# A change to a kernel

A Trainium2 kernel in raw Bass. Each change is traced through the code before it is run; then its result is given, and at the end why.

## The inputs

From the reference program:

~~~python
D_MODEL = 1024
BATCH = 1
SEQ = 512
DEPTH = 1
DEC_BATCH = 1
DEC_SEQ = 32
PAST_LEN = 256
CHUNK = 64
Q_BLOCK = 128
HEAD_DIM = 64
N_HEADS_A = 8
N_HEADS_B = 8
WIDTH_A = N_HEADS_A * HEAD_DIM
WIDTH_B = N_HEADS_B * HEAD_DIM
IDX_HEADS = 8
IDX_DIM = 64
TOPK_MAX = 256
ROPE_THETA = 500000.0
EPS = 1e-6
NEG_INF = -1e30
D_IN = 4 * WIDTH_A + IDX_HEADS * IDX_DIM + IDX_DIM + IDX_HEADS + 4 * WIDTH_B + 2 * D_MODEL
kernel_name = "dsa_stickbreaking_gated_hybrid_step"
_drawn_inputs = setup_inputs
def setup_inputs(seed: int = 0) -> dict:
    key = jax.random.key(seed)
    ks = jax.random.split(key, 16)
    nrm = lambda k, shape, scale: jax.random.normal(k, shape, jnp.float32) * scale
    return {
        "x_prompt": nrm(ks[0], (BATCH, SEQ, D_MODEL), 1.0),
        "x_sample": nrm(ks[1], (DEC_BATCH, DEC_SEQ, D_MODEL), 1.0),
        "cache_a_k": nrm(ks[2], (DEPTH, DEC_BATCH, PAST_LEN, N_HEADS_A, HEAD_DIM), 1.0),
        "cache_a_v": nrm(ks[3], (DEPTH, DEC_BATCH, PAST_LEN, N_HEADS_A, HEAD_DIM), 1.0),
        "cache_idx_k": nrm(ks[4], (DEPTH, DEC_BATCH, PAST_LEN, IDX_DIM), 1.0),
        "cache_b_k": nrm(ks[5], (DEPTH, DEC_BATCH, PAST_LEN, N_HEADS_B, HEAD_DIM), 1.0),
        "cache_b_v": nrm(ks[6], (DEPTH, DEC_BATCH, PAST_LEN, N_HEADS_B, HEAD_DIM), 1.0),
        "norm_g": 1.0 + nrm(ks[7], (DEPTH, D_MODEL), 0.02),
        "w_in": nrm(ks[8], (DEPTH, D_MODEL, D_IN), D_MODEL ** -0.5),
        "q_norm_g": 1.0 + nrm(ks[9], (DEPTH, HEAD_DIM), 0.02),
        "k_norm_g": 1.0 + nrm(ks[10], (DEPTH, HEAD_DIM), 0.02),
        "idx_k_norm_g": 1.0 + nrm(ks[11], (DEPTH, IDX_DIM), 0.02),
        "w_a_out": nrm(ks[12], (DEPTH, WIDTH_A, D_MODEL), WIDTH_A ** -0.5),
        "w_b_out": nrm(ks[13], (DEPTH, WIDTH_B, D_MODEL), WIDTH_B ** -0.5),
        "w_o": nrm(ks[14], (DEPTH, D_MODEL, D_MODEL), D_MODEL ** -0.5),
    }
def setup_inputs(seed=0):
    import zlib
    import numpy as np
    out = dict(_drawn_inputs(seed))
    spreads = {}
    factors = {'cache_b_k': 3.033, 'norm_g': 2.844, 'q_norm_g': 8.0, 'idx_k_norm_g': 2.759}
    for name, (base, spread) in spreads.items():
        noise = np.random.default_rng([zlib.crc32(name.encode()), seed]).standard_normal(out[name].shape)
        drawn = base * np.exp(spread * noise) if base else spread * noise
        out[name] = __import__('jax').numpy.asarray(drawn.astype(out[name].dtype))
    for name, factor in factors.items():
        out[name] = (out[name] * factor).astype(out[name].dtype)
    return out
~~~

## The kernel

This version passes the check below. Parts that the changes do not touch are left out, as marked.

~~~python
from contextlib import ExitStack
import numpy as np
import concourse.bass as bass
from concourse import mybir
F32 = mybir.dt.float32
F32R = mybir.dt.float32r
BF16 = mybir.dt.bfloat16
ALU = mybir.AluOpType
ACT = mybir.ActivationFunctionType
AX = mybir.AxisListType
P = 128
D = 1024
KC = D // P
SEQ, DEC, PAST = 512, 32, 256
NT = SEQ + DEC
HALF_NT = NT // 2
H, HD = 8, 64
PAIRS = H // 2
W = H * HD
# ... lines 20 to 25 left out
EPS = 1e-6
NEG = -1e30
TAKEN = -3e38
# ... lines 29 to 34 stand in the diff
WI = KI + HD
QB = WI + H
# ... lines 37 to 42 left out
PACK = 1280
# ... lines 44 to 48 left out
U = {name: i for i, (name, _) in enumerate(UNITS)}
# ... lines 50 to 53 left out
GROUPS = []
FIRST_GROUP, LAST_GROUP = {}, {}
for _u in range(N_PROJ):
    _kind = UNITS[_u][1]
    FIRST_GROUP[_u] = len(GROUPS)
# ... lines 59 to 62 left out
    else:
        GROUPS += [(_u, (f, h)) for f in range(UC // P) for h in range(2)]
# ... lines 65 to 71 stand in the diff
    return KC * KW if kind == "kw" else 2 * EC * P if kind == "mix" else KC * UC
def raw_count(u):
    return sum(32 if UNITS[v][1] in ("gate", "mix") else 16 for v in range(u % 2, u + 1, 2))
# ... lines 75 to 81 left out
ITEMS = ([("iq", p) for p in range(PAIRS)] + [("iqs", 0), ("ik", 0), ("ikx", 0)]
         + [("bk", p) for p in range(PAIRS)] + [("bkx", p) for p in range(PAIRS)]
         + [("ak", p) for p in range(PAIRS)] + [("akx", p) for p in range(PAIRS)]
         + [("aq", p) for p in range(PAIRS)] + [("aqs", 0)])
# ... lines 86 to 96 stand in the diff
def n_keys(b):
    return SKEYS if b == "s" else P * (b + 1)
def build(nc, x_prompt, x_sample, cache_a_k, cache_a_v, cache_idx_k, cache_b_k, cache_b_v, norm_g, w_in,
# ... lines 100 to 102 left out
    with ExitStack() as ctx:
# ... lines 104 to 106 left out
        def sb(name, cols, dt=F32):
            at = place[0]
            place[0] += (4 * cols + 31) // 32 * 32
            return sb_at(name, cols, dt, at)
        def sem(name):
            return ctx.enter_context(nc.semaphore(name))
        xhi = sb("xhi", KC * NT, F32R)[:, :].rearrange("p (c n) -> p c n", c=KC)
        xlo = sb("xlo", KC * NT, F32R)[:, :].rearrange("p (c n) -> p c n", c=KC)
# ... lines 115 to 124 left out
        tm = sb("tm", 5 * D)[:, :].rearrange("p (t n) -> p t n", t=5)
        at_wk = place[0]
        wk = sb("wk", 5 * PACK)[:, :].rearrange("p (s n) -> p s n", s=5)
# ... lines 128 to 132 left out
        square = sb("square", W)[:, :]
# ... lines 134 to 141 left out
        rope = sb("rope", 5 * 32)[:, :].rearrange("p (t n) -> p t n", t=5)
        gk = sb("gk", 3 * HD)[:, :].rearrange("p (a n) -> p a n", a=3)
# ... lines 144 to 150 stand in the diff
        top = sb("top", 4 * 8)[:, :].rearrange("p (b n) -> p b n", b=4)
        mx = sb("mx", 8)[:, :]
# ... lines 153 to 167 left out
        PS = ctx.enter_context(nc.psum_tensor("PS", [P, 8 * 512], F32))
        ps = PS[:, :].rearrange("p (b n) -> p b n", b=8)
# ... lines 170 to 175 stand in the diff
        cache_ak_in = sem("cache_ak_in")
        cache_av_in = sem("cache_av_in")
# ... lines 178 to 187 left out
        x_hi = sem("x_hi")
        x_lo = sem("x_lo")
        x_st, m_st, y_low = sem("x_st"), sem("m_st"), sem("y_low")
        sample_rows = sem("sample_rows")
        group_done = sem("group_done")
        group_out = sem("group_out")
# ... lines 194 to 198 left out
        item_done = sem("item_done")
        item_act = sem("item_act")
        item_dve = sem("item_dve")
# ... lines 202 to 207 left out
        nk_ss, nk_rs, k_rows = (sem(n) for n in ("nk_ss", "nk_rs", "k_rows"))
        nq_ss, nq_rs, q_rows = (sem(n) for n in ("nq_ss", "nq_rs", "q_rows"))
# ... lines 210 to 217 left out
        st_ki, st_kb, st_vb, st_ka, st_va, st_y = (sem(n) for n in ("st_ki", "st_kb", "st_vb", "st_ka", "st_va", "st_y"))
# ... lines 219 to 233 left out
        xp = x_prompt.rearrange("b (t p) d -> p (b t) d", p=P)
        xs = x_sample.rearrange("b s d -> (b s) d")
# ... lines 236 to 240 left out
        cstage_b = wk[:, 4, 256:1280].rearrange("p (t n) -> p t n", t=2)
        cstage_a = cstage_b
# ... lines 243 to 256 stand in the diff
                name, kind = UNITS[uu]
                dst, ready = wview(raw, uu), raw_ready[uu % 2]
                if kind in ("tm", "fm"):
                    c = COL[name[:2]] + UC * int(name[2])
                    sp.dma_start(dst, wi_v[:, :, c:c + UC]).then_inc(ready, 16)
                elif kind == "kw":
                    sp.dma_start(dst, wi_v[:, :, KI:KI + KW]).then_inc(ready, 16)
                elif kind == "gate":
                    c = P * int(name[4:])
                    sp.dma_start(dst[:, :, 0:P], wi_v[:, :, GA + c:GA + c + P]).then_inc(ready, 16)
                    sp.dma_start(dst[:, :, P:UC], wi_v[:, :, GB + c:GB + c + P]).then_inc(ready, 16)
                elif kind == "mix":
                    c = P * int(name[3:])
                    sp.dma_start(dst[:, 0:EC, :], wa_v[:, :, c:c + P]).then_inc(ready, 16)
                    sp.dma_start(dst[:, EC:2 * EC, :], wb_v[:, :, c:c + P]).then_inc(ready, 16)
# ... lines 272 to 280 stand in the diff
            sp.dma_start(vals[:, 4:6, :], cached(cache_b_v)).then_inc(cache_bv_in, 16)
# ... lines 282 to 284 left out
            sp.dma_start(rows_p(new_idx_k_p), tm[:, 0:4, W:W + HD]).then_inc(st_ki, 16)
            sp.dma_start(rows_s(new_idx_k_s), tm[0:DEC, 4, W:W + HD]).then_inc(st_ki, 16)
            load_unit(U["kb1"])
            sp.wait_ge(group_out, LAST_GROUP[U["vb1"]] + 1)
# ... lines 289 to 293 left out
            sp.wait_ge(group_out, LAST_GROUP[U["kb1"]] + 1)
            sp.wait_ge(sample_rows, sample_units("kb1"))
            sp.dma_start(rows_p(new_b_k_p), tm[:, 0:4, 0:W]).then_inc(st_kb, 16)
            sp.dma_start(rows_s(new_b_k_s), tm[0:DEC, 4, 0:W]).then_inc(st_kb, 16)
# ... lines 298 to 314 left out
            for uu in range(U["ub0"], len(UNITS)):
                load_unit(uu)
                if UNITS[uu][0] == "out1":
                    sp.wait_ge(mix_done, D // P)
                    sp.dma_start(res[:, 0:4, :], xp).then_inc(res_in, 16)
                    sp.dma_start(res[0:DEC, 4, :], xs).then_inc(res_in, 16)
            yp = y_prompt.rearrange("b (t p) d -> p (b t) d", p=P)
            ys = y_sample.rearrange("b s d -> (b s) d")
            for g in range(20):
                o, t = divmod(g, 5)
                sp.wait_ge(y_out, g + 1)
                dst, n = (yp[:, t, :], P) if t < 4 else (ys, DEC)
                sp.dma_start(dst[:, UC * o:UC * o + UC], res[0:n, t, UC * o:UC * o + UC]).then_inc(st_y, 16)
# ... lines 328 to 331 left out
        def _(pe):
# ... lines 333 to 335 left out
            for t, (t0, n) in enumerate(TILES):
# ... lines 337 to 339 left out
                for c in range(KC):
# ... lines 341 to 353 stand in the diff
                if UNITS[uu][1] == "tm" and part == 4:
                    pe.wait_ge(x_st, 1)
                    for c in range(KC):
                        for b in range(2):
                            mm = pe.matmul(bank[0:2 * DEC, 0:UC], xst[:, c, :], wview(wpart[b], uu)[:, c, :],
                                           start=(c + b == 0), stop=(c + b == KC))
                    mm.then_inc(group_done, 1)
                    return
                k = 0
                for c in range(KC):
                    for a, b in PASSES:
                        w = wview(wpart[b], uu)[:, c, :]
                        if UNITS[uu][1] == "tm":
                            t0, n = TILES[part]
                            out, lhsT, rhs = bank[0:n, 0:UC], xpart[a][:, c, t0:t0 + n], w
                        else:
                            f, h = part
                            m = KW if UNITS[uu][1] == "kw" else P
                            out, lhsT = bank[0:m, 0:HALF_NT], w[:, P * f:P * f + m]
                            rhs = xpart[a][:, c, HALF_NT * h:HALF_NT * (h + 1)]
                        mm = pe.matmul(out, lhsT, rhs, start=(k == 0), stop=(k == 23))
                        k += 1
                mm.then_inc(group_done, 1)
            def unit(name):
                for g in range(FIRST_GROUP[U[name]], LAST_GROUP[U[name]] + 1):
                    group(g)
            unit("kw")
            group(FIRST_GROUP[U["qi0"]])
            pe.wait_ge(group_out, LAST_GROUP[U["kw"]] + 1)
# ... lines 383 to 385 left out
            for g in range(FIRST_GROUP[U["qi0"]] + 1, LAST_GROUP[U["qi0"]] + 1):
                group(g)
            unit("qi1")
# ... lines 389 to 401 stand in the diff
                        last = pe.transpose(bank[:, P * t:P * t + P], tm[:, t, src[kind]:src[kind] + P], ident)
# ... lines 403 to 419 left out
            pe.wait_ge(item_act, by_act(I_ITEMS.stop))
            pe.wait_ge(item_dve, by_dve(I_ITEMS.stop))
# ... lines 422 to 512 left out
                last.then_inc(done, 1)
# ... lines 514 to 522 stand in the diff
                    cumulate(s - 1)
# ... lines 524 to 543 stand in the diff
                    for i in (3, 2, 0, 1):
# ... lines 545 to 569 left out
            g = FIRST_GROUP[U["ua0"]]
# ... lines 571 to 576 stand in the diff
                if 1 <= s <= 9:
# ... lines 578 to 584 left out
            pe.wait_ge(group_out, len(GROUPS))
# ... lines 586 to 618 left out
            def out_group(g, chunks):
                o, t = divmod(g, 5)
                uu = N_PROJ + 2 * (D // P) + o
                t0, n = TILES[t]
# ... lines 623 to 650 left out
        def _(act):
            chain = [0]
            def link(ins):
                chain[0] += 1
                ins.then_inc(act_chain, 1)
                act.wait_ge(act_chain, chain[0])
            def w_high(uu):
                act.wait_ge(raw_ready[uu % 2], raw_count(uu))
                if uu >= 2:
                    v = uu - 2
                    if v < N_PROJ:
                        act.wait_ge(group_done, LAST_GROUP[v] + 1)
                    elif UNITS[v][1] == "gate":
                        act.wait_ge(gates_done, (v - N_PROJ) // 2 + 1)
                    elif UNITS[v][1] == "mix":
                        act.wait_ge(mix_done, (v - N_PROJ) // 2 + 1)
                    else:
                        act.wait_ge(y_done, 5 * (v - N_PROJ - 2 * (D // P) + 1))
                n = unit_cols(uu)
                act.activation(whi[:, uu % 2, 0:n], raw[:, uu % 2, 0:n], ACT.Copy).then_inc(w_hi, 1)
            for t, (t0, n) in enumerate(TILES):
                act.wait_ge(x_in[t], 16)
                if t >= 1:
                    act.wait_ge(x_sq, t)
                act.activation(wk[0:n, 2, 0:D], tm[0:n, t, :], ACT.Square, accum_out=xss[0:n, t:t + 1]).then_inc(x_sq, 1)
# ... lines 676 to 682 stand in the diff
                uu, part = GROUPS[g]
                name = UNITS[uu][0]
                act.wait_ge(group_done, g + 1)
                bank = ps[:, BANK[g], :]
                if name[:2] == "kw":
                    ins = act.activation(wk[0:KW, 3, HALF_NT * part[1]:HALF_NT * (part[1] + 1)], bank[0:KW, 0:HALF_NT], ACT.Copy)
                elif name[:2] == "qb":
                    f, h = part
                    p = 2 * int(name[2]) + f
                    c1 = min(HALF_NT * (h + 1), SEQ) - HALF_NT * h
                    for r, hh in ((0, 2 * p), (HD, 2 * p + 1)):
                        ins = act.activation(qT[r:r + HD, hh, HALF_NT * h:HALF_NT * h + c1], bank[r:r + HD, 0:c1],
                                             ACT.Copy, scale=HD ** -0.5)
                        if c1 < HALF_NT:
                            ins = act.activation(qS[r:r + HD, hh, :], bank[r:r + HD, c1:HALF_NT], ACT.Copy, scale=HD ** -0.5)
                else:
                    t, (t0, n) = part, TILES[part]
                    c = UC * int(name[2])
                    if name[0] == "v":
                        dst = vals[0:n, t if t < 4 else 6, c:c + UC]
                    else:
                        c += W if name[:2] == "ka" else 0
                        dst = tm[0:n, t, c:c + UC]
                    if g == FIRST_GROUP[U["va0"]]:
                        act.wait_ge(st_vb, 32)
                    if g == FIRST_GROUP[U["qa0"]]:
                        act.wait_ge(st_kb, 32)
                    if g == FIRST_GROUP[U["ka0"]]:
                        act.wait_ge(st_ki, 32)
                    ins = act.activation(dst, bank[0:n, 0:UC], ACT.Copy)
                    if t == 4:
                        k = sample_units(name)
                        if k >= 2:
                            act.wait_ge(sample_rows, k - 1)
                        ins = act.activation(low_part[0:DEC, :], bank[DEC:2 * DEC, 0:UC], ACT.Copy)
                ins.then_inc(group_out, 1)
                if g == LAST_GROUP[uu] and high:
                    w_high(uu + 2)
            def evacuate_unit(name, first=0, high=True):
# ... lines 722 to 734 stand in the diff
                if kind in ("iqs", "aqs"):
                    v = bank[:, 0:PAIRS * DEC].rearrange("p (c n) -> p c n", c=PAIRS)
# ... lines 737 to 746 left out
            act.activation(tm[0:DEC, 4, W:W + KW], v[0:DEC, 4, :], ACT.Copy).then_inc(kw_out, 1)
# ... lines 748 to 763 left out
            evacuate_unit("kb1")
            evacuate_unit("qb0", high=False)
# ... lines 766 to 772 stand in the diff
                    act.wait_ge(l_done, s)
# ... lines 774 to 785 left out
            def weights(s):
# ... lines 787 to 790 left out
                for n, c, w in ([(P, 0, PACK)] if s < H else [(P, 0, 512), (DEC, 512, 256)]):
                    last = act.activation(wk[0:n, 3 + s % 2, c:c + w], flat[0:n, base + c:base + c + w], ACT.Exp)
                last.then_inc(a_done, 1)
# ... lines 794 to 811 stand in the diff
                    act.wait_ge(p_done, s)
                pr = wk[:, s % 2, :]
# ... lines 814 to 818 left out
            def turned(s):
# ... lines 820 to 822 left out
                dst = wk[:, 2 + s % 2, :]
# ... lines 824 to 830 left out
            g = FIRST_GROUP[U["ua0"]]
# ... lines 832 to 837 stand in the diff
                    if s == 0:
                        act.wait_ge(st_ka, 32)
                    u_tile, bank = u_group(g + 1)
                    act.wait_ge(group_done, g + 2)
                    act.activation(u_tile, bank, ACT.Copy).then_inc(group_out, 1)
# ... lines 843 to 867 left out
            for o in range(D // UC):
# ... lines 869 to 874 left out
                act.activation(low_part[0:DEC, :], ps[DEC:2 * DEC, g % 8, 0:UC], ACT.Copy).then_inc(y_low, 1)
        @block.vector
        def _(dve):
            chain = [0]
            def link(ins):
                chain[0] += 1
                ins.then_inc(dve_chain, 1)
                dve.wait_ge(dve_chain, chain[0])
            def w_low(uu):
                dve.wait_ge(w_hi, uu + 1)
# ... lines 885 to 904 stand in the diff
                n, T, nh = x.shape[0], x.shape[1], x.shape[2]
# ... lines 906 to 913 left out
            def heads(n, t0, t1, c, nh):
                return tm[0:n, t0:t1, c:c + HD * nh].rearrange("p t (h d) -> p t h d", h=nh)
# ... lines 916 to 929 left out
            dve.wait_ge(group_out, LAST_GROUP[U["qi1"]] + 1)
# ... lines 931 to 933 left out
            for c in range(2):
                dve.tensor_copy(tm[:, 0:4, 5 * P + HD * c:5 * P + HD * c + HD], tm[:, 0:4, W:W + HD])
# ... lines 936 to 946 stand in the diff
                elif kind in ("iqs", "aqs"):
                    v = bank[:, 0:PAIRS * DEC].rearrange("p (c n) -> p c n", c=PAIRS)
# ... lines 949 to 954 left out
                last.then_inc(item_dve, 1)
# ... lines 956 to 963 left out
            for n, (h, b) in enumerate(DOTS):
# ... lines 965 to 967 left out
                if h == 0:
                    dve.tensor_scalar(scores(b), r, w, None, ALU.mult).then_inc(acc_done, 1)
# ... lines 970 to 1005 left out
                item(n)
# ... lines 1007 to 1029 stand in the diff
                dve.sem_inc(rows, 1)
            def spans(s):
# ... lines 1032 to 1045 left out
            def weighed(s, done, out, c):
                dve.wait_ge(done, s + 1)
                if s < H:
                    dve.tensor_copy(oT[:, c + s // 2, 0:SEQ], ps[:, 6, :]).then_inc(out, 1)
                else:
                    dve.tensor_copy(oT[:, c:c + PAIRS, SEQ:NT],
# ... lines 1052 to 1091 stand in the diff
                    dve.wait_ge(pt_done, s - 1)
                if s >= 1:
# ... lines 1094 to 1106 left out
                dve.tensor_scalar(nmx[:, 0:k], mx[:, 0:k], -1.0, None, ALU.mult).then_inc(mx_done, 1)
# ... lines 1108 to 1116 left out
            for s in range(11):
                if s < 9:
                    masked(s)
                if s < H:
                    if s == 0:
                        dve.wait_ge(st_ka, 32)
                    u_tile, bank = u_group(g)
                    dve.wait_ge(group_done, g + 1)
# ... lines 1125 to 1130 stand in the diff
                    g += 2
                if s >= 2 and (s % 2 or s - 2 == H):
                    weighed(s - 2, av_done, av_out, 0)
            for k in range(4):
# ... lines 1135 to 1137 left out
                dve.tensor_tensor(oT[:, c:c + 2, :], oT[:, c:c + 2, :], sgu[:, c:c + 2, :], ALU.mult).then_inc(os_done, 1)
            for k in range(4):
                c = (4, 6, 0, 2)[k]
                dve.wait_ge(o_hi, k + 1)
                dve.tensor_tensor(olo[:, c:c + 2, :], oT[:, c:c + 2, :], ohi[:, c:c + 2, :].bitcast(F32),
                                  ALU.subtract).then_inc(o_lo, 1)
# ... lines 1144 to 1159 left out
            for g in range(20):
# ... lines 1161 to 1164 left out
                ins = dve.tensor_tensor(v, v, ps[0:n, g % 8, 0:UC], ALU.add)
                if t == 4:
                    dve.wait_ge(y_low, o + 1)
                    link(ins)
                    ins = dve.tensor_tensor(v, v, low_part[0:DEC, :], ALU.add)
# ... lines 1170 to 1173 left out
        def _(pool):
            chain = [0]
            def link(ins):
                chain[0] += 1
                ins.then_inc(pool_chain, 1)
                pool.wait_ge(pool_chain, chain[0])
# ... lines 1180 to 1199 stand in the diff
            pool.wait_ge(const_ready, 5)
# ... lines 1201 to 1203 left out
            link(pool.memset(later, NEG))
            link(pool.affine_select(later, later, [[-1, P]], ALU.is_ge, 0.0, base=0, channel_multiplier=1))
# ... lines 1206 to 1212 stand in the diff
                c = UC * int(name[2])
                if name[0] == "v":
                    dst = vals[0:DEC, 6, c:c + UC]
                else:
                    c += W if name[:2] == "ka" else 0
                    dst = tm[0:DEC, 4, c:c + UC]
                pool.tensor_tensor(dst, dst, low_part[0:DEC, :], ALU.add).then_inc(sample_rows, 1)
            add_sample("qi0")
            pool.wait_ge(ki_ss, 1)
            link(inverse_root(nrs[:, 0:4, 0], nss[:, 0:4, 0], HD, None, 4))
# ... lines 1223 to 1233 stand in the diff
                pool.wait_ge(lh_done, s + 1)
# ... lines 1235 to 1239 left out
            for s in range(10):
                for _ in range(2):
                    if g <= LAST_GROUP[U["qa1"]]:
                        if g == LAST_GROUP[GROUPS[g][0]]:
                            add_sample(UNITS[GROUPS[g][0]][0])
# ... lines 1245 to 1253 stand in the diff
            pool.wait_ge(pv_out, 5)
            for k in range(4):
# ... lines 1256 to 1258 left out
                pool.tensor_tensor(oT[:, c:c + 2, :], oT[:, c:c + 2, :], u[:, c:c + 2, :], ALU.mult).then_inc(ou_done, 1)
            pool.wait_ge(group_done, len(GROUPS))
# ... lines 1261 to 1268 left out
def rope_tables():
    half = HR
# ... lines 1271 to 1294 left out
    for i, shape in enumerate(_OUTS):
# ... lines 1296 to 1299 left out
~~~

## The check

Each version is built for the chip and then run in the instruction-level simulator with its race detector on. The run must end, and the outputs must be finite and agree with the reference within bounds. A version can fail by a data race, a semaphore race, a deadlock, NaN or inf, wrong values, a read of memory that it has not written, or a refusal by the build. The simulator fills memory that was never written with NaN and refuses most reads of bytes that still belong to an earlier tile.

## Change 1, to the kernel above

~~~diff
--- before.py
+++ after.py
@@ -29,6 +29,7 @@
 ROT = HD // 4
 HR = ROT // 2
 UC = 256
+XSLOT = [0, 1, 3, 4, 0]
 TILES = [(0, P), (P, P), (2 * P, P), (3 * P, P), (SEQ, DEC)]
 QA, KA, VA, UA, QI = (W * i for i in range(5))
 KI = QI + W
@@ -65,7 +66,7 @@
     LAST_GROUP[_u] = len(GROUPS) - 1
 BANK = []
 for _g, (_u, _) in enumerate(GROUPS):
-    _busy = U["ka0"] <= _u <= U["qa1"] or _u >= U["ua0"]
+    _busy = U["ka0"] <= _u <= U["qa1"] or _u >= U["ua0"] or FIRST_GROUP[U["va0"]] <= _g < FIRST_GROUP[U["va0"]] + 2
     BANK.append(7 if _busy or _g % 2 else 6)
 def unit_cols(u):
     kind = UNITS[u][1]
@@ -86,11 +87,12 @@
 I_ITEMS = range(0, 7)
 B_ITEMS = range(7, 15)
 A_ITEMS = range(15, 28)
-ITEM_BANKS = 6
+ITEM_BANK = [3 + n - 23 if n >= 23 else n % 6 for n in range(len(ITEMS))]
+ITEM_ON_ACT = [15 <= n < 23 or n % 2 == 0 for n in range(len(ITEMS))]
 def by_act(n):
-    return (n + 1) // 2
+    return sum(ITEM_ON_ACT[:n])
 def by_dve(n):
-    return n // 2
+    return n - by_act(n)
 SCORED = [3, 2, 1, "s"]
 DOTS = [(h, b) for h in range(H) for b in SCORED]
 ROUNDS = {3: TOPK_P // 8, 2: TOPK_P // 8, 1: TOPK_P // 8, "s": TOPK_S // 8}
@@ -144,7 +146,7 @@
         gx = sb("gx", KC)[:, :]
         xss = sb("xss", 8)[:, :]
         xrs = sb("xrs", 8)[:, :]
-        half = sb("half", 5 * H)[:, :]
+        halves = sb("halves", 5 * H)[:, :]
         nss = sb("nss", 5 * H)[:, :].rearrange("p (t h) -> p t h", t=5)
         nrs = sb("nrs", 5 * H)[:, :].rearrange("p (t h) -> p t h", t=5)
         wis = sb("wis", 5 * H)[:, :].rearrange("p (t h) -> p t h", t=5)
@@ -170,6 +172,8 @@
         flat = PS[:, :]
         x_in = [sem(f"x_in{t}") for t in range(5)]
         const_in = sem("const_in")
+        gx_in = sem("gx_in")
+        x_lo_pool = sem("x_lo_pool")
         cache_i_in = sem("cache_i_in")
         cache_bk_in = sem("cache_bk_in")
         cache_bv_in = sem("cache_bv_in")
@@ -243,14 +247,6 @@
         block = ctx.enter_context(nc.Block())
         @block.sync
         def _(sp):
-            for t in range(4):
-                sp.dma_start(tm[:, t, :], xp[:, t, :]).then_inc(x_in[t], 16)
-            sp.dma_start(tm[0:DEC, 4, :], xs).then_inc(x_in[4], 16)
-            sp.dma_start(gx, norm_g).then_inc(const_in, 16)
-            sp.dma_start(rope, rope_const).then_inc(const_in, 16)
-            sp.dma_start(gk[:, 0, :], q_norm_g).then_inc(const_in, 16)
-            sp.dma_start(gk[:, 1, :], k_norm_g).then_inc(const_in, 16)
-            sp.dma_start(gk[:, 2, :], idx_k_norm_g).then_inc(const_in, 16)
             def load_unit(uu):
                 if uu >= 2:
                     sp.wait_ge(w_lo, uu - 1)
@@ -272,9 +268,20 @@
                 else:
                     c = UC * int(name[3:])
                     sp.dma_start(dst, wo_v[:, :, c:c + UC]).then_inc(ready, 16)
-            for uu in range(0, 3):
+            for t in range(4):
+                sp.dma_start(tm[:, t, :], xp[:, t, :]).then_inc(x_in[t], 16)
+                if t == 0:
+                    sp.dma_start(gx, norm_g).then_inc(gx_in, 16)
+            sp.dma_start(tm[0:DEC, 4, :], xs).then_inc(x_in[4], 16)
+            load_unit(0)
+            sp.dma_start(rope, rope_const).then_inc(const_in, 16)
+            sp.dma_start(gk[:, 0, :], q_norm_g).then_inc(const_in, 16)
+            sp.dma_start(gk[:, 1, :], k_norm_g).then_inc(const_in, 16)
+            sp.dma_start(gk[:, 2, :], idx_k_norm_g).then_inc(const_in, 16)
+            for uu in range(1, 3):
                 load_unit(uu)
-            sp.wait_ge(x_lo, 5)
+            sp.wait_ge(x_lo_pool, 2)
+            sp.wait_ge(x_lo, 3)
             for c in range(2):
                 sp.dma_start(cstage_i[:, :, HD * c:HD * c + HD], cached(cache_idx_k)).then_inc(cache_i_in, 16)
             sp.dma_start(cstage_b, cached(cache_b_k)).then_inc(cache_bk_in, 16)
@@ -341,13 +348,14 @@
                     col = 1024 * (t % 2) + P * c
                     last = pe.transpose(flat[:, col:col + n], tm[0:n, t, P * c:P * c + P], ident[0:n, 0:n])
                 last.then_inc(x_tr, 1)
-            pe.wait_ge(x_lo, 3)
+            pe.wait_ge(x_lo, 1)
+            pe.wait_ge(x_lo_pool, 2)
             def group(g):
                 uu, part = GROUPS[g]
                 if g == FIRST_GROUP[uu]:
                     pe.wait_ge(w_lo, uu + 1)
                 if g == 1:
-                    pe.wait_ge(x_lo, 5)
+                    pe.wait_ge(x_lo, 3)
                 if group_evacuated_before(g):
                     pe.wait_ge(group_out, group_evacuated_before(g))
                 bank = ps[:, BANK[g], :]
@@ -389,13 +397,14 @@
             unit("vb0")
             def item(n):
                 kind, p = ITEMS[n]
-                if n >= ITEM_BANKS:
-                    m = n - ITEM_BANKS + 1
-                    if (m - 1) % 2 == 0:
-                        pe.wait_ge(item_act, by_act(m))
+                before = [m for m in range(n) if ITEM_BANK[m] == ITEM_BANK[n]]
+                if before:
+                    m = before[-1]
+                    if ITEM_ON_ACT[m]:
+                        pe.wait_ge(item_act, by_act(m + 1))
                     else:
-                        pe.wait_ge(item_dve, by_dve(m))
-                bank = ps[:, n % ITEM_BANKS, :]
+                        pe.wait_ge(item_dve, by_dve(m + 1))
+                bank = ps[:, ITEM_BANK[n], :]
                 src = {"ik": 5 * P, "bk": P * p, "ak": W + P * p, "iq": P * p, "aq": P * p}
                 if kind in src:
                     for t in range(4):
@@ -514,9 +523,8 @@
             g = FIRST_GROUP[U["ka0"]]
             for s in range(11):
                 for part in range(2):
-                    if g <= LAST_GROUP[U["qa1"]]:
-                        group(g)
-                        g += 1
+                    group(g)
+                    g += 1
                     if part == 0 and s < 9:
                         z(s)
                 if 1 <= s <= 9:
@@ -524,20 +532,22 @@
                 if s >= 2:
                     weigh(s - 2, wk[:, 3 + s % 2, :], a_done, pv_out, pv_done, lambda h, b: 256 * b + DEC * h)
             pe.wait_ge(pv_out, 5)
-            unit("va0")
+            for g in range(g, LAST_GROUP[U["va0"]] + 1):
+                group(g)
             unit("va1")
             pe.wait_ge(k_rows, 1)
             pe.wait_ge(cache_ak_in, 16)
             for n in A_ITEMS:
                 if ITEMS[n] == ("aq", 0):
                     pe.wait_ge(q_rows, 1)
+                    pe.wait_ge(group_out, LAST_GROUP[U["va1"]] + 1)
                 item(n)
-            pe.wait_ge(item_act, by_act(A_ITEMS.stop))
-            pe.wait_ge(item_dve, by_dve(A_ITEMS.stop))
-            pe.wait_ge(group_out, LAST_GROUP[U["va1"]] + 1)
             pe.wait_ge(sample_rows, sample_units("va1"))
             pe.wait_ge(cache_av_in, 16)
             def logits(s):
+                if s == 0:
+                    pe.wait_ge(item_act, by_act(A_ITEMS.stop - PAIRS))
+                    pe.wait_ge(item_dve, by_dve(A_ITEMS.stop - PAIRS))
                 if s >= 1:
                     pe.wait_ge(mx_done, s)
                 if s < H:
@@ -571,6 +581,9 @@
             for s in range(11):
                 if s < 9:
                     logits(s)
+                if s == 0:
+                    pe.wait_ge(item_act, by_act(A_ITEMS.stop))
+                    pe.wait_ge(item_dve, by_dve(A_ITEMS.stop))
                 if s < H:
                     group(g)
                     g += 1
@@ -676,7 +689,7 @@
             w_high(0)
             for t, (t0, n) in enumerate(TILES):
                 act.wait_ge(x_g, t + 1)
-                act.activation(xhi[:, :, t0:t0 + n], wk[:, t % 2, 0:KC * n].rearrange("p (c n) -> p c n", c=KC),
+                act.activation(xhi[:, :, t0:t0 + n], wk[:, XSLOT[t], 0:KC * n].rearrange("p (c n) -> p c n", c=KC),
                                ACT.Copy).then_inc(x_hi, 1)
             w_high(1)
             def evacuate(g, high=True):
@@ -722,13 +735,13 @@
                 for g in range(FIRST_GROUP[U[name]] + first, LAST_GROUP[U[name]] + 1):
                     evacuate(g, high)
             def item(n):
-                if n % 2:
+                if not ITEM_ON_ACT[n]:
                     return
                 item_out(act, n).then_inc(item_act, 1)
             def item_out(eng, n):
                 kind, p = ITEMS[n]
                 eng.wait_ge(item_done, n + 1)
-                bank = ps[:, n % ITEM_BANKS, :]
+                bank = ps[:, ITEM_BANK[n], :]
                 if kind in ("iq", "aq"):
                     eng.activation(qT[0:HD, 2 * p, 0:SEQ], bank[0:HD, :], ACT.Copy)
                     return eng.activation(qT[HD:P, 2 * p + 1, 0:SEQ], bank[HD:P, :], ACT.Copy)
@@ -766,7 +779,7 @@
             for n in B_ITEMS:
                 item(n)
             w_high(U["qb0"] + 2)
-            evacuate_unit("qb1")
+            evacuate_unit("qb1", high=False)
             def softplus(s):
                 act.wait_ge(z_done, s + 1)
                 if s >= 1:
@@ -794,18 +807,21 @@
             g = FIRST_GROUP[U["ka0"]]
             for s in range(11):
                 for part in range(2):
-                    if g <= LAST_GROUP[U["qa1"]]:
-                        evacuate(g)
-                        g += 1
+                    if not (s < 2 and part):
+                        evacuate(g, high=g != LAST_GROUP[U["qa1"]])
+                    g += 1
                     if part == 0 and s < 9:
                         softplus(s)
+                    if s == 0 and part == 0:
+                        w_high(U["qb1"] + 2)
                 if 1 <= s <= 9:
                     weights(s - 1)
-            evacuate_unit("va0")
+                if s == 9:
+                    w_high(U["qa1"] + 2)
+            evacuate_unit("va0", 2)
             evacuate_unit("va1", high=False)
             for n in A_ITEMS:
                 item(n)
-            w_high(U["va1"] + 2)
             def exps(s):
                 act.wait_ge(mx_done, s + 1)
                 if s >= 1:
@@ -832,6 +848,8 @@
             for s in range(11):
                 if s < 9:
                     exps(s)
+                if s == 0:
+                    w_high(U["va1"] + 2)
                 if 1 <= s <= 9:
                     turned(s - 1)
                 if s < H:
@@ -885,20 +903,38 @@
                 n = unit_cols(uu)
                 dve.tensor_tensor(wlo[:, uu % 2, 0:n], raw[:, uu % 2, 0:n], whi[:, uu % 2, 0:n].bitcast(F32),
                                   ALU.subtract).then_inc(w_lo, 1)
-            for t, (t0, n) in enumerate(TILES):
+            def x_scale(t):
+                t0, n = TILES[t]
                 dve.wait_ge(x_rs, t + 1)
                 dve.tensor_scalar(tm[0:n, t, :], tm[0:n, t, :], xrs[0:n, t:t + 1], None, ALU.mult).then_inc(x_scaled, 1)
-            dve.wait_ge(const_in, 80)
             def x_gain(t):
                 t0, n = TILES[t]
                 dve.wait_ge(x_tr, t + 1)
-                if t >= 2:
-                    dve.wait_ge(x_lo, t - 1)
+                if t == 4:
+                    dve.wait_ge(x_lo_pool, 1)
                 src = flat[:, 1024 * (t % 2):1024 * (t % 2) + D].rearrange("p (c n) -> p c n", c=KC)[:, :, 0:n]
-                dst = wk[:, t % 2, 0:KC * n].rearrange("p (c n) -> p c n", c=KC)
+                dst = wk[:, XSLOT[t], 0:KC * n].rearrange("p (c n) -> p c n", c=KC)
                 dve.tensor_tensor(dst, src, gx.unsqueeze(2).to_broadcast([P, KC, n]), ALU.mult).then_inc(x_g, 1)
-            for t in range(5):
-                x_gain(t)
+            def x_low(t):
+                t0, n = TILES[t]
+                dve.wait_ge(x_hi, t + 1)
+                src = wk[:, XSLOT[t], 0:KC * n].rearrange("p (c n) -> p c n", c=KC)
+                dve.tensor_tensor(xlo[:, :, t0:t0 + n], src, xhi[:, :, t0:t0 + n].bitcast(F32), ALU.subtract).then_inc(x_lo, 1)
+            x_scale(0)
+            x_scale(1)
+            dve.wait_ge(gx_in, 16)
+            x_gain(0)
+            x_scale(2)
+            x_gain(1)
+            x_scale(3)
+            x_gain(2)
+            x_scale(4)
+            x_low(1)
+            x_gain(3)
+            x_gain(4)
+            x_low(3)
+            x_low(4)
+            dve.wait_ge(const_in, 64)
             for uu in range(4):
                 w_low(uu)
             def rotate(x, tt):
@@ -936,11 +972,11 @@
                 last = dve.tensor_copy(tm[0:DEC, 4, 5 * P + HD * c:5 * P + HD * c + HD], tm[0:DEC, 4, W:W + HD])
             last.then_inc(i_rows, 1)
             def item(n):
-                if n % 2 == 0:
+                if ITEM_ON_ACT[n]:
                     return
                 kind, p = ITEMS[n]
                 dve.wait_ge(item_done, n + 1)
-                bank = ps[:, n % ITEM_BANKS, :]
+                bank = ps[:, ITEM_BANK[n], :]
                 if kind in ("iq", "aq"):
                     dve.tensor_copy(qT[0:HD, 2 * p, 0:SEQ], bank[0:HD, :])
                     last = dve.tensor_copy(qT[HD:P, 2 * p + 1, 0:SEQ], bank[HD:P, :])
@@ -1007,23 +1043,32 @@
             w_low(9)
             for _ in range(2):
                 topk_round(next(rounds))
-            w_low(10)
-            def norm_sums(c, ss):
+            def norm_sums(c, half, ss):
+                h0, w = 4 * half, W // 2
                 for t, (t0, n) in enumerate(TILES):
-                    v = tm[0:n, t, c:c + W]
-                    link(dve.tensor_tensor(square[0:n, :], v, v, ALU.mult))
-                    link(dve.tensor_reduce(nss[0:n, t, :], square[0:n, :].rearrange("p (h d) -> p h d", h=H), AX.X, ALU.add))
+                    v = tm[0:n, t, c + w * half:c + w * half + w]
+                    sq = square[0:n, w * (t % 2):w * (t % 2) + w]
+                    link(dve.tensor_tensor(sq, v, v, ALU.mult))
+                    last = dve.tensor_reduce(nss[0:n, t, h0:h0 + 4], sq.rearrange("p (h d) -> p h d", h=4), AX.X, ALU.add)
+                    if t % 2:
+                        link(last)
+                link(last)
                 dve.sem_inc(ss, 1)
-            def norm_scale(c, rs):
-                dve.wait_ge(rs, 1)
+            def half_heads(n, t0, t1, c, half):
+                return heads(n, t0, t1, c + half * W // 2, 4)
+            def norm_scale(c, half, rs):
+                dve.wait_ge(rs, half + 1)
                 for n, t0, t1 in ((P, 0, 4), (DEC, 4, 5)):
-                    v = heads(n, t0, t1, c, H)
-                    link(dve.tensor_tensor(v, v, nrs[0:n, t0:t1, :].unsqueeze(3).to_broadcast([n, t1 - t0, H, HD]), ALU.mult))
-            def norm_gain(c, a):
+                    v = half_heads(n, t0, t1, c, half)
+                    root = nrs[0:n, t0:t1, 4 * half:4 * half + 4].unsqueeze(3).to_broadcast([n, t1 - t0, 4, HD])
+                    last = dve.tensor_tensor(v, v, root, ALU.mult)
+                link(last)
+            def norm_gain(c, half, a):
                 for n, t0, t1 in ((P, 0, 4), (DEC, 4, 5)):
-                    v = heads(n, t0, t1, c, H)
-                    gain = gk[0:n, a, :].unsqueeze(1).unsqueeze(1).to_broadcast([n, t1 - t0, H, HD])
-                    link(dve.tensor_tensor(v, v, gain, ALU.mult))
+                    v = half_heads(n, t0, t1, c, half)
+                    gain = gk[0:n, a, :].unsqueeze(1).unsqueeze(1).to_broadcast([n, t1 - t0, 4, HD])
+                    last = dve.tensor_tensor(v, v, gain, ALU.mult)
+                link(last)
             def norm_rotate(c, rows):
                 rotate(heads(P, 0, 4, c, H), slice(0, 4))
                 rotate(heads(DEC, 4, 5, c, H), slice(4, 5))
@@ -1052,40 +1097,51 @@
                                     ps[:, 6, 0:PAIRS * DEC].rearrange("p (c n) -> p c n", c=PAIRS)).then_inc(out, 1)
             g = FIRST_GROUP[U["ka0"]]
             for s in range(11):
+                if s < 2:
+                    t = GROUPS[g + 1][1]
+                    if s == 0:
+                        dve.wait_ge(st_ki, 32)
+                    dve.wait_ge(group_done, g + 2)
+                    dve.tensor_copy(tm[:, t, W:W + UC], ps[:, BANK[g + 1], 0:UC]).then_inc(group_out, 1)
                 if s < 9:
                     softplus_sum(s)
+                if s == 0:
+                    w_low(U["qb1"] + 2)
                 for _ in range(2):
-                    if g <= LAST_GROUP[U["qa1"]]:
-                        if g == LAST_GROUP[GROUPS[g][0]]:
-                            w_low(GROUPS[g][0] + 2)
-                        g += 1
+                    if g <= LAST_GROUP[U["qa1"]] and g == LAST_GROUP[GROUPS[g][0]]:
+                        w_low(GROUPS[g][0] + 2)
+                    g += 1
                 if s >= 2 and (s % 2 or s - 2 == H):
                     weighed(s - 2, pv_done, pv_out, 4)
-                if s < 5:
-                    for _ in range(2):
+                if s < 6:
+                    for _ in range(1 if s < 2 else 2):
                         topk_round(next(rounds))
-                if s == 5:
+                if s == 6:
                     topk_end()
                 if s == 5:
                     dve.wait_ge(group_out, LAST_GROUP[U["ka1"]] + 1)
                     dve.wait_ge(sample_rows, sample_units("ka1"))
-                    norm_sums(W, nk_ss)
-                if s == 6:
-                    norm_scale(W, nk_rs)
+                    norm_sums(W, 0, nk_ss)
+                    norm_sums(W, 1, nk_ss)
                 if s == 7:
-                    norm_gain(W, 1)
+                    norm_scale(W, 0, nk_rs)
+                    norm_scale(W, 1, nk_rs)
                 if s == 8:
+                    norm_gain(W, 0, 1)
+                    norm_gain(W, 1, 1)
+                if s == 9:
+                    norm_sums(0, 0, nq_ss)
                     norm_rotate(W, k_rows)
             dve.wait_ge(group_out, LAST_GROUP[U["qa1"]] + 1)
             dve.wait_ge(sample_rows, sample_units("qa1"))
-            norm_sums(0, nq_ss)
-            norm_scale(0, nq_rs)
-            norm_gain(0, 0)
+            norm_sums(0, 1, nq_ss)
+            for half in range(2):
+                norm_scale(0, half, nq_rs)
+                norm_gain(0, half, 0)
             norm_rotate(0, q_rows)
             w_low(U["va0"] + 2)
             for n in A_ITEMS:
                 item(n)
-            w_low(U["va1"] + 2)
             def masked(s):
                 dve.wait_ge(lg_done, s + 1)
                 if s >= 2:
@@ -1125,6 +1181,8 @@
                     dve.tensor_copy(u_tile, bank).then_inc(group_out, 1)
                 if s < 9:
                     normed(s)
+                if s == 0:
+                    w_low(U["va1"] + 2)
                 if s < H:
                     if g + 1 == LAST_GROUP[GROUPS[g + 1][0]]:
                         w_low(GROUPS[g + 1][0] + 2)
@@ -1180,20 +1238,22 @@
             pool.memset(ident, 0.0).then_inc(const_ready, 1)
             pool.memset(tri_f, -1.0).then_inc(const_ready, 1)
             pool.memset(ones_f, -1.0).then_inc(const_ready, 1)
-            pool.memset(half, -0.5)
+            pool.memset(halves, -0.5)
             pool.wait_ge(const_ready, 3)
             pool.affine_select(ident, ident, [[-1, P]], ALU.not_equal, 1.0, base=0, channel_multiplier=1).then_inc(const_ready, 1)
             def inverse_root(out, sums, n, width, cols):
                 link(pool.tensor_scalar(sums, sums, 1.0 / n, EPS, ALU.mult, ALU.add))
-                return pool.tensor_tensor(out, sums, half[0:sums.shape[0], 0:cols] if width is None else width, ALU.pow)
+                return pool.tensor_tensor(out, sums, halves[0:sums.shape[0], 0:cols] if width is None else width, ALU.pow)
             for t, (t0, n) in enumerate(TILES):
                 pool.wait_ge(x_sq, t + 1)
                 inverse_root(xrs[0:n, t:t + 1], xss[0:n, t:t + 1], D, None, 1).then_inc(x_rs, 1)
             for t, (t0, n) in enumerate(TILES):
-                pool.wait_ge(x_hi, t + 1)
-                src = wk[:, t % 2, 0:KC * n].rearrange("p (c n) -> p c n", c=KC)
-                pool.tensor_tensor(xlo[:, :, t0:t0 + n], src, xhi[:, :, t0:t0 + n].bitcast(F32), ALU.subtract).then_inc(x_lo, 1)
-            pool.wait_ge(x_lo, 5)
+                if t in (0, 2):
+                    pool.wait_ge(x_hi, t + 1)
+                    src = wk[:, XSLOT[t], 0:KC * n].rearrange("p (c n) -> p c n", c=KC)
+                    pool.tensor_tensor(xlo[:, :, t0:t0 + n], src, xhi[:, :, t0:t0 + n].bitcast(F32),
+                                       ALU.subtract).then_inc(x_lo_pool, 1)
+            pool.wait_ge(x_lo, 3)
             pool.tensor_copy(xst[:, :, 0:DEC], xhi[:, :, SEQ:NT].bitcast(F32))
             pool.tensor_copy(xst[:, :, DEC:2 * DEC], xlo[:, :, SEQ:NT].bitcast(F32)).then_inc(x_st, 1)
             pool.affine_select(tri_f, tri_f, [[-1, P]], ALU.is_ge, 0.0, base=0, channel_multiplier=1).then_inc(const_ready, 1)
@@ -1206,7 +1266,7 @@
             for q in (qT, qS):
                 link(pool.memset(q[HD:P, 0:H:2, :], 0.0))
                 link(pool.memset(q[0:HD, 1:H:2, :], 0.0))
-            pool.wait_ge(const_in, 80)
+            pool.wait_ge(const_in, 64)
             pool.tensor_scalar(gk[:, 0, :], gk[:, 0, :], HD ** -0.5, 0.0, ALU.mult, ALU.add).then_inc(const_ready, 1)
             def add_sample(name):
                 pool.wait_ge(group_out, LAST_GROUP[U[name]] + 1)
@@ -1223,11 +1283,16 @@
             inverse_root(nrs[0:DEC, 4:5, 0], nss[0:DEC, 4:5, 0], HD, None, 1).then_inc(ki_rs, 1)
             for name in ("qi1", "vb0", "vb1", "kb0", "kb1"):
                 add_sample(name)
-            def norm_root(ss, rs):
-                pool.wait_ge(ss, 1)
-                link(inverse_root(nrs[:, 0:4, :].rearrange("p t h -> p (t h)"), nss[:, 0:4, :].rearrange("p t h -> p (t h)"),
-                                  HD, None, 4 * H))
-                inverse_root(nrs[0:DEC, 4, :], nss[0:DEC, 4, :], HD, None, H).then_inc(rs, 1)
+            def norm_root(ss, half, rs):
+                pool.wait_ge(ss, half + 1)
+                for n, t0, t1 in ((P, 0, 4), (DEC, 4, 5)):
+                    sums, out = (v[0:n, t0:t1, 4 * half:4 * half + 4] for v in (nss, nrs))
+                    exponent = halves[0:n, 0:4 * (t1 - t0)].rearrange("p (t h) -> p t h", h=4)
+                    link(pool.tensor_scalar(sums, sums, 1.0 / HD, EPS, ALU.mult, ALU.add))
+                    last = pool.tensor_tensor(out, sums, exponent, ALU.pow)
+                    if n == P:
+                        link(last)
+                last.then_inc(rs, 1)
             def spans(s):
                 return [(P, 0, PACK)] if s < H else [(P, 0, 512), (DEC, 512, 256)]
             def split(s):
@@ -1245,9 +1310,10 @@
                         g += 1
                 if s < 9:
                     split(s)
-                if s == 5:
-                    norm_root(nk_ss, nk_rs)
-            norm_root(nq_ss, nq_rs)
+                if s in (5, 6):
+                    norm_root(nk_ss, s - 5, nk_rs)
+            norm_root(nq_ss, 0, nq_rs)
+            norm_root(nq_ss, 1, nq_rs)
             add_sample("va0")
             add_sample("va1")
             pool.wait_ge(group_out, len(GROUPS))
~~~

### Trace

1. Hunks in order.
   - `XSLOT`: x staging moves to `wk` slots 0, 1, 3, 4, 0.
   - `BANK`: the first two `va0` groups go to bank 7.
   - `ITEM_BANK`, `ITEM_ON_ACT`, `by_act`, `by_dve`: new bank and engine maps for the items.
   - `half` becomes `halves`. `gx_in` and `x_lo_pool` are added, and `const_in` ends at 64.
   - SP: `load_unit(0)` comes earlier, and the staging waits change.
   - PE: x waits, item waits, two `va0` groups in the s loop, `aq` items in banks 3..7, split waits around `logits(0)`.
   - ACT: `XSLOT`, skipped groups at s<2, moved `w_high`.
   - DVE: interleaved x phase, two group evacuations, moved `w_low`, top-k spacing, half-width norms.
   - Pool: x low for t=0 and 2, `norm_root` by halves.

2. x phase, can it lock? DVE runs `x_scale(0)`, `x_scale(1)`, `x_gain(0)` (needs `x_tr` 1, so scale 0), `x_scale(2)`, `x_gain(1)`, `x_scale(3)`, `x_gain(2)`. Transpose 2 needs scale 2, already issued, and a PSUM half freed by gain 0. `x_scale(4)` needs `x_rs` 5, which Pool gives before it touches `x_hi`. `x_low(1)` needs `x_hi` 2. ACT gets there after `w_high(0)`, whose load SP issues before any wait. `x_gain(4)` needs `x_lo_pool` 1, from Pool at t=0 after `x_hi` 1. There is no cycle in the printed waits. PE's lines 337 to 339 are left out.

3. x slots. Slot 0 is rewritten at t=4. Its readers for t=0 are ACT and Pool; Pool waited on ACT, and `dve.wait_ge(x_lo_pool, 1)` covers both. Slot 2 stays ACT's square scratch. Slot 3 is read by Pool (t=2) and rewritten by ACT's `kw` evacuation, which follows a PE group behind `pe.wait_ge(x_lo_pool, 2)`. Slot 4 (t=3) is reloaded by SP after `x_lo` 3 and `x_lo_pool` 2, and `x_lo` 3 is `x_low(4)`, after `x_low(3)` on the same queue.

4. Does PE read written x columns? Group 0 reads columns 0..271, tiles 0, 1, 2: Pool's two and `x_lo` 1 (tile 1). Group 1 needs tiles 3 and 4: `x_lo` 3. Pool's `xst` copy waits for `x_lo` 3, which is tile 4. Each semaphore has one incrementing engine.

5. Constants. Four DMAs give 64, and both printed waits say 64; `gx` has its own 16. `load_unit(2)` needs `w_low(0)`, which needs those DMAs, issued earlier. Closed.

6. Group numbers: `kw` 2, six tm units of 5, two `qb` units of 4 make 40, so `ka0` starts at 40 and `va0` at 60. PE runs 22 groups, 40..61. ACT skips 41 and 43; DVE takes exactly g+1 at s=0 and 1 (t=1 and 3) into `tm[:, t, W:W+UC]`, the same columns as ACT's `c += W`. Could `group_out` be met by the wrong engine? All are in bank 7, so group 41 waits for 40's evacuation, and 42 waits for 41's. The increments alternate in a forced order. The bank has one reader at a time.

7. Could DVE's early wait at s=0 hang? It wants group 41, which PE issues after `z(0)` and after ACT's evacuation of 40. None of these needs `softplus_sum(0)`. At s=1, `z(1)` could need only work already issued by DVE. `st_ki` 32 is awaited before the write.

8. Weights. `w_high(10)` moves to s=0 after `softplus(0)` and `w_low(10)` after `softplus_sum(0)`; `ka1` starts at group 45, s=2. `w_high(11)` and `w_low(11)` occur at s=2, group 44. `w_high(14)` is now after `weights(8)` at s=9, and DVE's `w_low(14)` waits for it. `weights(8)` needs `cumulate(8)`, which rests on DVE work of s=8. PE reaches it past `weigh(6)`, whose bank was freed by `weighed(5)` at s=7. `w_low(13)` runs at s=7, so group 60 has `w_lo` 14. Orders 10, 11, 12, 13, 14, 15, 16 match on both engines.

9. Does early `va0` destroy B values? ACT writes `vals[:, 0, 0:256]` and `vals[:, 1, 0:256]` after groups 60 and 61, which PE issues after `weigh(7)`. Still to come is `weigh(8)`, the sample one, which should use cached slots 4, 5 and the sample's slot 6 (the sample's V rows go to slot 6). Slots 0 and 1 are free of it. Group 62 is even, bank 6, and stands behind `pe.wait_ge(pv_out, 5)`.

10. k norm. DVE sums both halves at s=5 with `group_out` and `sample_rows` awaited. Pool answers at its s=5 and 6, after `split(5)` and `split(6)`. DVE asks at s=7. DVE has issued `softplus_sum(6)` by then, so there is no cycle. In `norm_sums`, square halves alternate: t=2 overwrites the half that reduce 0 read, but t=1's linked multiply and reduce lie between, on an engine the Trainium skill (PSUM page) calls strict FIFO. The t=4 reduce is linked after the loop, once.

11. q norm at s=9 has no wait in sight: `norm_sums(0, 0, nq_ss)` reads `qa0` rows, the sample's corrected by Pool. What orders it? `weighed(7)` runs before it in the same trip and waits for `pv_done` 8. That follows `weights(7)`, `cumulate(7)` and `split(7)` on Pool. `add_sample("qa0")` is at Pool's s=7, before `split(7)`, and it waited for `group_out` 55. Each Q7 core keeps its own order, so split's completion covers it. Half 1 has explicit waits. `nss` and `nrs` half 0 were released by `nk_rs` 2 and linked reads.

12. `norm_root`: `[n, 4, 4]` operands agree with `halves[0:n, 0:16]`; the scale is linked before the power, and the first power before the second pass. The second power's completion releases DVE. Top-k rounds: 1+1+2·4 = 10, formerly 5·2 = 10. `topk_end` moves to s=6, before `masked`.

13. Items. Items 15..22 lie in banks 3,4,5,0,1,2,3,4, all on ACT; 23..27 in banks 3..7. Item 23 waits for item 21, 24 for 22, 25 for 17. Banks 6 and 7 are covered by `group_out` of `va1` before `aq` 0. `by_act(24)`=16 and `by_dve(24)`=8 include `aq` 0, whose head 0 `logits(0)` needs, and items 18..20 in banks 0..2. Remaining items are drained before the first `ua0` group in bank 7 and before `logits(1)`. The base of the logits is left out; banks 0..2 fit a 1280 pack. `qS` is needed only at s=8.

14. Late weights: `w_high(16)` follows `exps(0)`, `w_low(16)` follows `normed(0)`. Unit 16 is wanted at group 74, after s=0, and `w_low(17)` comes at s=1. Closed.

15. SP lines 298 to 314 are left out. `k_rows` now comes after `w_low(14)`, so a store waiting on it must stand behind `load_unit(14)`. Before the change it did not have to. This cannot be decided from the printed lines.

16. No fault is found. The riskiest new access is DVE's read of `qa0` rows at s=9, held by `weighed(7)`'s `dve.wait_ge(done, s + 1)` through `split(7)`. The unseen SP order is the residual hang risk. The forecast is a pass.

Verdict before the run: it passes the check (chance of passing: 80 in 100).

### Result

The version passed the check.

## Why change 1 passed

A near version failed with a data race:

~~~text
PsumBankConflict: PSUM bank conflict (core 0): PE WRITE(PS) and the earlier Activation READ(PS) both use PSUM bank 0, partitions 0-31, and nothing orders them: the earlier instruction is Activation instruction #212 and engine PE is only synchronized with Activation instructions through #211.
Prior Instruction I-5308 : ACT Activation wait:S[item_done]>=25 out=[dt.float32@q_flat_55_set+1024:[[4352, 64], [1, 512]]] in=[dt.float32@PS_set:[[4096, 64], [1, 512]], 0, 1, 0] func=ActivationFunctionType.Copy 
[cut]
~~~

From that version to this one (the hunks that bear on the fault; 6 others are left out):

~~~diff
--- before.py
+++ after.py
@@ -88,9 +88,10 @@
 B_ITEMS = range(7, 15)
 A_ITEMS = range(15, 28)
-ITEM_BANKS = 6
+ITEM_BANK = [3 + n - 23 if n >= 23 else n % 6 for n in range(len(ITEMS))]
+ITEM_ON_ACT = [15 <= n < 23 or n % 2 == 0 for n in range(len(ITEMS))]
 def by_act(n):
-    return (n + 1) // 2
+    return sum(ITEM_ON_ACT[:n])
 def by_dve(n):
-    return n // 2
+    return n - by_act(n)
 SCORED = [3, 2, 1, "s"]
 DOTS = [(h, b) for h in range(H) for b in SCORED]
@@ -397,11 +398,12 @@
             def item(n):
                 kind, p = ITEMS[n]
-                if n >= ITEM_BANKS:
-                    m = n - ITEM_BANKS + 1
-                    if (m - 1) % 2 == 0:
-                        pe.wait_ge(item_act, by_act(m))
+                before = [m for m in range(n) if ITEM_BANK[m] == ITEM_BANK[n]]
+                if before:
+                    m = before[-1]
+                    if ITEM_ON_ACT[m]:
+                        pe.wait_ge(item_act, by_act(m + 1))
                     else:
-                        pe.wait_ge(item_dve, by_dve(m))
-                bank = ps[:, n % ITEM_BANKS, :]
+                        pe.wait_ge(item_dve, by_dve(m + 1))
+                bank = ps[:, ITEM_BANK[n], :]
                 src = {"ik": 5 * P, "bk": P * p, "ak": W + P * p, "iq": P * p, "aq": P * p}
                 if kind in src:
@@ -539,14 +541,12 @@
                 if ITEMS[n] == ("aq", 0):
                     pe.wait_ge(q_rows, 1)
+                    pe.wait_ge(group_out, LAST_GROUP[U["va1"]] + 1)
                 item(n)
-            pe.wait_ge(group_out, LAST_GROUP[U["va1"]] + 1)
             pe.wait_ge(sample_rows, sample_units("va1"))
             pe.wait_ge(cache_av_in, 16)
             def logits(s):
-                first = A_ITEMS.stop - PAIRS - 1
-                if s % 2 == 0:
-                    n = first + s // 2 + 1
-                    pe.wait_ge(item_act, by_act(n))
-                    pe.wait_ge(item_dve, by_dve(n))
+                if s == 0:
+                    pe.wait_ge(item_act, by_act(A_ITEMS.stop - PAIRS))
+                    pe.wait_ge(item_dve, by_dve(A_ITEMS.stop - PAIRS))
                 if s >= 1:
                     pe.wait_ge(mx_done, s)
@@ -582,4 +582,7 @@
                 if s < 9:
                     logits(s)
+                if s == 0:
+                    pe.wait_ge(item_act, by_act(A_ITEMS.stop))
+                    pe.wait_ge(item_dve, by_dve(A_ITEMS.stop))
                 if s < H:
                     group(g)
@@ -733,5 +736,5 @@
                     evacuate(g, high)
             def item(n):
-                if n % 2:
+                if not ITEM_ON_ACT[n]:
                     return
                 item_out(act, n).then_inc(item_act, 1)
@@ -739,5 +742,5 @@
                 kind, p = ITEMS[n]
                 eng.wait_ge(item_done, n + 1)
-                bank = ps[:, n % ITEM_BANKS, :]
+                bank = ps[:, ITEM_BANK[n], :]
                 if kind in ("iq", "aq"):
                     eng.activation(qT[0:HD, 2 * p, 0:SEQ], bank[0:HD, :], ACT.Copy)
@@ -970,9 +973,9 @@
             last.then_inc(i_rows, 1)
             def item(n):
-                if n % 2 == 0:
+                if ITEM_ON_ACT[n]:
                     return
                 kind, p = ITEMS[n]
                 dve.wait_ge(item_done, n + 1)
-                bank = ps[:, n % ITEM_BANKS, :]
+                bank = ps[:, ITEM_BANK[n], :]
                 if kind in ("iq", "aq"):
                     dve.tensor_copy(qT[0:HD, 2 * p, 0:SEQ], bank[0:HD, :])
~~~

The tightest spot is `logits(0)`, which now starts while the last query items are still being copied out of PSUM. It waits only for `by_act(A_ITEMS.stop - PAIRS)` and its DVE twin, that is items 0 to 23.

The near version waited for the same items at s=0: `first` was 23, n was 24, and the counts were 12 and 12. Its banks, however, were `n % ITEM_BANKS`, so item 24, `("aq", 1)`, sat in bank 0 and ACT read it. The message names that copy: ACT, `S[item_done]>=25`, bank 0, output offset 1024, which is head 2 of `qT`. PE is synchronised only through #211, the instruction before it. The PE write is cut off; it is likely `logits(0)`, whose next item wait, n = 25 at s=2, would have covered item 24.

In the passing version `ITEM_BANK` puts items 23 to 27 in banks 3 to 7. Only items 18 to 20 last used banks 0 to 2, and the s=0 wait covers them. The drain to `by_act(A_ITEMS.stop)` and `by_dve(A_ITEMS.stop)` stands before the first `ua0` group and before `logits(1)`. The kernel before the change drained every item before any logits.

The PSUM page gives the rule: two engines on one bank and quadrant need ordering, reads included. The checker's message applies it.

On a chip. No chip run of this version is shown, and a pass in the simulator leaves that open.

The trace in hindsight. The forecast was right. Step 13 decided it: items 18 to 20 in banks 0 to 2, items 23 to 27 in banks 3 to 7, and `by_act(24)`=16 with `by_dve(24)`=8, all of which recount correctly. Step 16 ranked the `qa0` read as riskiest, while the near version broke at the access that step 13 closed. Step 13's "banks 0..2 fit a 1280 pack" rests on a left-out logits base, step 9's "should use cached slots 4, 5" on left-out operands, and step 15 on left-out SP lines. The pass settles step 15's hang doubt for the simulator.

To carry over. When a full drain before a PSUM writer is narrowed to a prefix of items, list the bank of every item outside the prefix and check that the writer's banks exclude them until the later drain.
